# A change to a kernel

A Trainium2 kernel in Tile. Each change is traced through the code before it is run; then its result is given, and at the end why.

## The inputs

From the reference program:

~~~python
D_MODEL = 1024
BATCH = 1
SEQ = 2048
DEPTH = 1
CHUNK = 64
D_MIX = D_MODEL
SWA_HEAD_DIM = 64
SWA_HEADS = (D_MIX // 2) // SWA_HEAD_DIM
SWA_KV_HEADS = 2
SWA_WIDTH = SWA_HEADS * SWA_HEAD_DIM
SWA_KV_WIDTH = SWA_KV_HEADS * SWA_HEAD_DIM
WINDOW = 128
WINDOW_CHUNKS = WINDOW // CHUNK
HGRN_HEAD_DIM = 128
HGRN_WIDTH = D_MIX - SWA_WIDTH
HGRN_HEADS = HGRN_WIDTH // HGRN_HEAD_DIM
IN_SIZES = (SWA_WIDTH, SWA_KV_WIDTH, SWA_KV_WIDTH,
            HGRN_WIDTH, HGRN_WIDTH, HGRN_WIDTH, HGRN_WIDTH)
D_IN = sum(IN_SIZES)
IN_SPLITS = [int(v) for v in np.cumsum(IN_SIZES)[:-1]]
MEM_LEN = 256
XATTN_HEADS = 4
XATTN_HEAD_DIM = D_MODEL // XATTN_HEADS
D_FF = ((8 * D_MODEL // 3 + 255) // 256) * 256
RMS_EPS = 1e-6
NEG_INF = -1e30
kernel_name = "hymba_swa_sink_hgrn2_xattn_layer"
_drawn_inputs = setup_inputs
def setup_inputs(seed: int = 0) -> dict:
    key = jax.random.key(seed)
    ks = jax.random.split(key, 24)
    f32 = jnp.float32
    def nrm(k, shape, scale):
        return jax.random.normal(k, shape, f32) * scale
    def gain(k, shape):
        return 1.0 + 0.05 * jax.random.normal(k, shape, f32)
    return {
        "x": nrm(ks[0], (BATCH, SEQ, D_MODEL), 1.0),
        "mem": nrm(ks[1], (BATCH, MEM_LEN, D_MODEL), 1.0),
        "w_in": nrm(ks[2], (DEPTH, D_MODEL, D_IN), D_MODEL ** -0.5),
        "sinks": nrm(ks[3], (DEPTH, SWA_HEADS), 0.5),
        "hgrn_lb": nrm(ks[4], (DEPTH + 1, HGRN_WIDTH), 0.1),
        "hgrn_onorm": gain(ks[5], (DEPTH, HGRN_HEAD_DIM)),
        "w_out": nrm(ks[6], (DEPTH, D_MIX, D_MODEL), D_MIX ** -0.5),
        "g_mix_pre": gain(ks[7], (DEPTH, D_MODEL)),
        "g_mix_post": gain(ks[8], (DEPTH, D_MODEL)),
        "g_mem": gain(ks[9], (DEPTH, D_MODEL)),
        "g_x_pre": gain(ks[10], (DEPTH, D_MODEL)),
        "g_x_post": gain(ks[11], (DEPTH, D_MODEL)),
        "wq_x": nrm(ks[12], (DEPTH, D_MODEL, D_MODEL), D_MODEL ** -0.5),
        "wk_x": nrm(ks[13], (DEPTH, D_MODEL, D_MODEL), D_MODEL ** -0.5),
        "wv_x": nrm(ks[14], (DEPTH, D_MODEL, D_MODEL), D_MODEL ** -0.5),
        "wo_x": nrm(ks[15], (DEPTH, D_MODEL, D_MODEL), D_MODEL ** -0.5),
        "g_ffn_pre": gain(ks[16], (DEPTH, D_MODEL)),
        "g_ffn_post": gain(ks[17], (DEPTH, D_MODEL)),
        "w_gate": nrm(ks[18], (DEPTH, D_MODEL, D_FF), D_MODEL ** -0.5),
        "w_up": nrm(ks[19], (DEPTH, D_MODEL, D_FF), D_MODEL ** -0.5),
        "w_down": nrm(ks[20], (DEPTH, D_FF, D_MODEL), D_FF ** -0.5),
    }
def setup_inputs(seed=0):
    import zlib
    import numpy as np
    out = dict(_drawn_inputs(seed))
    spreads = {}
    factors = {'sinks': 8.0, 'hgrn_lb': 5.468}
    for name, (base, spread) in spreads.items():
        noise = np.random.default_rng([zlib.crc32(name.encode()), seed]).standard_normal(out[name].shape)
        drawn = base * np.exp(spread * noise) if base else spread * noise
        out[name] = __import__('jax').numpy.asarray(drawn.astype(out[name].dtype))
    for name, factor in factors.items():
        out[name] = (out[name] * factor).astype(out[name].dtype)
    return out
~~~

## The kernel

This version passes the check below. Parts that the changes do not touch are left out, as marked.

~~~python
import contextlib
import itertools
import numpy as np
import concourse.bacc as _bacc
import concourse.bass as bass
import concourse.tile as tile
from concourse import bass_utils, mybir
from concourse.masks import make_identity
F32 = mybir.dt.float32
F32R = mybir.dt.float32r
I32 = mybir.dt.int32
AF = mybir.ActivationFunctionType
ALU = mybir.AluOpType
AX = mybir.AxisListType
P = 128
T = 2048
D = 1024
M = 256
DIN = 2816
DFF = 2816
KT = D // P
NFF = DFF // P
NB = 2
TB = T // NB
NPB = TB // P
NT = T // P
# ... lines 27 to 31 left out
def tc_pool(tc, name):
    return tc.tile_pool(name=name, bufs=2, space=bass.MemoryType.PSUM, reuse_waits="tile")
FOUR = {k: (k, 2) for k in "gtsh"}
MOST = dict(g=("m", 6), t=("m", 6), s=("s", 2), h=("s", 2))
class Layer:
    def __init__(self, tc, I, out):
        self.tc = tc
        self.nc = tc.nc
        self.I = I
        self.out = out
    def small(self, role, w=1):
        self._n += 1
        return self.sm.tile([P, w], F32, tag=role, name=f"{role}_{self._n}")
    def io_tile(self, tag):
        self._n += 1
        return self.io.tile([P, D], F32, tag=tag, name=f"{tag}_{self._n}", bufs=3 if tag == "x" else 2)
    def banks(self, at, name, **bufs):
        self.psum = at.enter_context(tc_pool(self.tc, name))
        self.kinds = bufs
    def bank(self, kind):
        self._n += 1
        tag, bufs = self.kinds[kind]
        return self.psum.tile([P, 512], F32, tag=tag, name=f"ps{tag}_{self._n}", bufs=bufs)
    def load(self, dst, src):
        self.nc.sync.dma_start(dst, src)
    def store(self, dst, src):
        self.nc.sync.dma_start(dst, src)
    def gain(self, ap):
        self._n += 1
        g = self.gp.tile([P, D], F32, tag="g", name=f"g_{self._n}")
        self.load(g, ap[0:1, :].broadcast_to([P, D]))
        return g
    def rstd(self, parts, n, role):
        nc = self.nc
        v = self.small(role + "_v")
        if len(parts) == 2:
            nc.gpsimd.tensor_scalar(v, parts[0], parts[1], 1.0 / n, ALU.add, ALU.mult)
            w = self.small(role + "_w")
            nc.gpsimd.tensor_scalar(w, v, EPS, None, ALU.add)
            v = w
        else:
            nc.gpsimd.tensor_scalar(v, parts[0], 1.0 / n, EPS, ALU.mult, ALU.add)
        r = self.small(role + "_r")
        nc.gpsimd.tensor_tensor(r, v, self.mhalf[:, 0:1], ALU.pow)
        return r
    def pre_norm(self, h, g, in_place=False):
# ... lines 78 to 81 left out
        r = self.rstd([ss], D, "n")
# ... lines 83 to 86 left out
    def transpose_split(self, u, hi_of, lo_of, kinds="sh"):
        nc = self.nc
        for q in range(2):
            ps = self.bank(kinds[q])
# ... lines 91 to 95 left out
            nc.vector.tensor_tensor(lo_of(q), pv, f32(hi_of(q)), ALU.subtract)
    def raw_tile(self):
        self._n += 1
        return self.wp.tile([P, D], F32, tag="raw", name=f"raw_{self._n}", bufs=2)
    def split_tiles(self):
        self._n += 1
        hi = self.wp.tile([P, D], F32R, tag="hi", name=f"whi_{self._n}", bufs=2)
        lo = self.wp.tile([P, D], F32R, tag="lo", name=f"wlo_{self._n}", bufs=2)
        return hi, lo
    def split(self, raw, hi, lo, lo_engine=None):
        nc = self.nc
        nc.gpsimd.tensor_scalar(hi, raw, 1.0, 1.0, ALU.mult, ALU.mult)
        (lo_engine or nc.vector).tensor_tensor(lo, raw, f32(hi), ALU.subtract)
    def wcols(self, w, c0, lo_engine=None):
        raw = self.raw_tile()
        self.load(raw.rearrange("p (k c) -> p k c", k=KT), w[:, c0:c0 + P].rearrange("(k p) c -> p k c", p=P))
        hi, lo = self.split_tiles()
        self.split(raw, hi, lo, lo_engine)
# ... lines 114 to 117 left out
        for i, ((ah, al), (bh, bl)) in enumerate(pairs):
# ... lines 119 to 121 left out
    def run(self):
        tc, nc, I = self.tc, self.nc, self.I
        self._n = 0
        kw = dict(reuse_waits="tile")
# ... lines 126 to 132 left out
        self.qk_d = tc.dram_tile([D, D], F32, name="qk_d")
        self.vo_d = tc.dram_tile([D, D], F32, name="vo_d")
# ... lines 135 to 137 left out
        with (
            tc.tile_pool(name="cst", bufs=1) as self.cst,
            tc.tile_pool(name="sm", bufs=3, **kw) as self.sm,
            tc.tile_pool(name="edge", bufs=1, side="right") as edge,
        ):
# ... lines 143 to 145 left out
            with (
                tc.tile_pool(name="gp", bufs=1, **kw) as self.gp,
                tc.tile_pool(name="big", bufs=4, **kw) as self.big,
            ):
                self.mix()
    def mix(self):
        tc, I = self.tc, self.I
        kw = dict(reuse_waits="tile")
        with contextlib.ExitStack() as left:
            def pool(name, at, **k):
                return at.enter_context(tc.tile_pool(name=name, bufs=1, **k, **kw))
            self.mc = pool("mc", left)
            self.r_x = self.cst.tile([P, NT], F32, name="r_x")
            with (
                tc.tile_pool(name="t1", bufs=3, **kw) as self.ts,
                tc.tile_pool(name="t2", bufs=3, **kw) as self.tb,
                tc.tile_pool(name="s1", bufs=2, side="right", **kw) as self.st_pool,
# ... lines 163 to 171 left out
            with tc.tile_pool(name="sw", bufs=1, side="right", **kw) as self.sw:
# ... lines 173 to 188 left out
            phases = self.phases(self.jobs(), None, lambda: self.io_tile("z"))
            with tc.tile_pool(name="xp", bufs=1, side="right", **kw) as self.xp:
# ... lines 191 to 199 left out
            with (
                tc.tile_pool(name="t3", bufs=3, **kw) as self.ts,
                tc.tile_pool(name="t4", bufs=3, **kw) as self.tb,
                tc.tile_pool(name="s3", bufs=2, side="right", **kw) as self.st_pool,
# ... lines 204 to 215 left out
    def fold_cross(self):
# ... lines 217 to 223 left out
        def projected(w):
            dst = [ph.tile([P, KT, M], F32R, tag=f"kv{i}", name=f"kv{i}_{self._n}") for i in range(2)]
# ... lines 226 to 260 left out
        for h in range(4):
            banks = [[self.bank(k) for k in "sh"] for _ in range(2)]
            for i in range(2):
                j = 2 * h + i
                raw = raw_tile()
# ... lines 266 to 284 left out
    def mix_consts(self):
        nc, ph = self.nc, self.mc
        I = self.I
# ... lines 288 to 301 left out
        on = ph.tile([P, 1], F32, name="on_raw")
# ... lines 303 to 333 left out
    def pair_tile(self):
        self._n += 1
        return self.st_pool.tile([P, 2, D], F32, tag="pair", name=f"pair_{self._n}", bufs=5)
# ... lines 337 to 342 left out
    def in_first(self):
        nc, I = self.nc, self.I
        stage = []
        def x_loads(s, tiles):
            if tiles[0] == 0:
                stage.append(self.tb.tile([P, 4, D], F32, tag="T", name=f"x0_{s}", bufs=3))
            for i in tiles:
                self.load(stage[s][:, i, :], I["x"][(4 * s + i) * P:(4 * s + i + 1) * P, :])
                if s + i == 0:
                    self.g_mix = self.gain(I["g_mix_pre"])
        x_loads(0, (0, 1))
        junk = self.tb.tile([P, 4, D], F32, tag="T", name="x0_j", bufs=3)
        T, raw = {}, {}
        key = {(0, 0): 1, (1, 0): 2, (0, 1): 8, (1, 1): 3}
        def flipped(s, i, kinds):
# ... lines 358 to 360 left out
            for q in range(2):
                ps = self.bank(kinds[q])
# ... lines 363 to 365 left out
                banks.append(ps.rearrange("p (j t) -> p j t", j=4))
            return banks
        def copied(s, i, banks):
            for q in range(2):
                nc.scalar.activation(raw[q, s][:, :, i * P:(i + 1) * P], banks[q], AF.Copy)
        def parts(s, i, q):
            o = slice(i * P, (i + 1) * P)
            return T[key[q, s]][:, 0, :, o], T[key[q, s]][:, 1, :, o]
        def first(i, kinds):
            banks = flipped(0, i, kinds)
            for q in range(2):
                hi, lo = parts(0, i, q)
                nc.scalar.activation(hi, banks[q], AF.Copy)
                nc.vector.tensor_tensor(lo, banks[q], f32(hi), ALU.subtract)
            return banks
        def later(i):
            banks = flipped(1, i, "sh")
            copied(1, i, banks)
            for q in range(2):
                self.split2(raw[q, 1][:, :, i * P:(i + 1) * P], *parts(1, i, q), "P")
        for s in range(2):
            for q in range(2):
                self._n += 1
                raw[q, s] = self.pair_tile().rearrange("p a d -> p (a d)").rearrange("p (k t) -> p k t", k=4)
        for q in range(2):
            for s in range(2):
                T[key[q, s]] = self.big.tile([P, 2, 4, 512], F32R, tag="big", name=f"u0_{q}{s}")
        second = {}
        def fetch():
            for s in range(2):
                for q in range(2):
                    r = self.pair_tile().rearrange("p a d -> p (a d)").rearrange("p (k t) -> p k t", k=4)
                    self.load(r, self.un_d[4 * q:4 * q + 4, :, s * 512:(s + 1) * 512].rearrange("k p t -> p k t"))
                    second[q, s] = r
                    yield
        beside = [(), (0,), (1, 2), (3,), (4,), (5,), (6,), (7,), (), (), ()]
        get = fetch()
# ... lines 403 to 409 stand in the diff
        b1 = first(1, "gt")
        next(phases)
        b2 = first(2, "gt")
        copied(0, 0, b0)
        b3 = first(3, "sh")
        copied(0, 1, b1)
        copied(0, 2, b2)
        copied(0, 3, b3)
        next(phases)
        for i in range(4):
            later(i)
        self.mix_consts()
        for _ in phases:
            pass
        for _ in get:
            pass
        u = []
        for s in range(2):
            u.append([])
            for q in range(2):
                self._n += 1
                t = self.big.tile([P, 2, 4, 512], F32R, tag="big", name=f"u1_{q}{s}")
                r = second[q, s]
                for k in (0, 2):
                    self.split2(r[:, k:k + 2], t[:, 0, k:k + 2], t[:, 1, k:k + 2], "A")
                u[s] += [(t[:, 0, k, :], t[:, 1, k, :]) for k in range(4)]
        return u
    def in_block(self, ca, cb, beside, get, between):
        nc, w = self.nc, self.I["w_in"]
        z, x = [], []
        def load(t, j):
            if between and j:
                between()
            for i, c in enumerate((ca, cb)):
                self.load(t[:, :, i * P:(i + 1) * P], w[j * 512:(j + 1) * 512, c * P:(c + 1) * P]
                          .rearrange("(k p) c -> p k c", p=P))
        def stream(kind):
            for n in beside:
                t = self.pair_tile()
                self.load(t[:, 0, :], self.I["x"][TB + n * P:TB + (n + 1) * P, :])
                x.append((n, t))
            for _ in range(3):
                next(iter(get), None)
            return self.streamed(load, 4, kind)
        def out(i, j, a, b):
            if not z:
                z.append(self.pair_tile())
            c0 = (ca, cb)[i] * P
            zs = z[0][:, i, j * 512:(j + 1) * 512]
            if b is not None:
                nc.vector.tensor_tensor(zs, a, b, ALU.add)
# ... lines 461 to 473 left out
        def after():
# ... lines 475 to 555 left out
    def swa_front(self, n, kinds):
# ... lines 557 to 559 left out
        nk = 2 if n else 1
        kinds = itertools.cycle(kinds)
# ... lines 562 to 590 left out
        S = []
# ... lines 592 to 595 left out
                s = ph.tile([P, 2, M], F32, tag="S", name=f"S{n}_{g}{i2}", bufs=6)
# ... lines 597 to 622 left out
    def swa_back(self, n, kinds, S, vs):
        nc, ph = self.nc, self.sw
        nk = len(vs)
        o = M - nk * P
        kinds = itertools.cycle(kinds)
# ... lines 628 to 649 left out
    def hgrn_front(self, n, kinds):
# ... lines 651 to 653 left out
        kinds = itertools.cycle(kinds)
        def get(t, c):
            self.load(t, z[c:c + 512, t0:t0 + P].rearrange("(h p) t -> p h t", p=P))
            return t
        def new(tag, bufs=1, w=P):
# ... lines 659 to 668 left out
        at = self.atz[n % 2]
# ... lines 670 to 701 left out
    def hgrn_out(self, n, kinds, q6, at, vt, W):
# ... lines 703 to 706 left out
        for h in range(4):
            hs = slice(h * P, (h + 1) * P)
            nc.tensor.matmul(ps[:, hs], at[:, h, :], vt[:, h, :], start=True, stop=False)
            nc.tensor.matmul(ps[:, hs], q6[:, h, :], W[:, h, :], start=False, stop=True)
        ss = self.small("h_ss", 4)
        on = ph.tile([P, 4, P], F32, tag="on", name=f"on{n}")
# ... lines 713 to 715 left out
        nc.gpsimd.tensor_scalar(vv, ss, 1.0 / P, EPS, ALU.mult, ALU.add)
# ... lines 717 to 721 left out
    def hgrn_last(self, n, kinds, on, sg):
        nc = self.nc
        ps = self.bank(kinds[0])
# ... lines 725 to 728 left out
        self.store(self.y_d[4:8, :, n * P:(n + 1) * P].rearrange("k p t -> p k t"), sg)
    def hgrn(self, pairs, kinds):
        f, o = {}, {}
        for n in itertools.chain(pairs, (None, None)):
            if f:
                m, (q6, at, kt, vt) = f.popitem()
                W = self.hgrn_state(m, kinds, kt, vt)
            else:
                m = None
            if n is not None:
                f[n] = self.hgrn_front(n, kinds)
            if o:
                l, v = o.popitem()
                self.hgrn_last(l, kinds, *v)
            if m is not None:
                o[m] = self.hgrn_out(m, kinds, q6, at, vt, W)
            yield
    def swa(self, pairs, kinds):
        last = None
        for n in itertools.chain(pairs, (None,)):
            cur = None if n is None else (n, kinds) + self.swa_front(n, kinds)
            if last is not None:
                self.swa_back(*last)
            last = cur
            yield
    STEPS = {"s": (1, 5, 6, 3, 7, 2, 4), "p": (1, 2, 8, 3), "q": (1, 2, 8, 3)}
    TAKES = {"s": (1,) * 7, "p": (2, 2, 0, 0), "q": (4, 0, 0, 0)}
    BLOCK = {1: (0, 0), 8: (0, 1), 2: (1, 0), 3: (1, 1)}
    def split2(self, raw, hi, lo, engine):
        if engine == "A":
            self.nc.scalar.activation(hi, raw, AF.Copy)
# ... lines 760 to 789 stand in the diff
        for j in range(2):
            self._n += 1
            t = self.ts.tile([P, 4, 256], F32, tag="raw", name=f"sraw_{self._n}", bufs=self.raws)[:, :nk, :]
            load(t, j)
            raw.append(t)
        yield None
        a11, a21 = raw[0][:, :, 0:P], raw[0][:, :, P:2 * P]
        a12, a22 = raw[1][:, :, 0:P], raw[1][:, :, P:2 * P]
        def made(src, e):
            self._n += 1
            t = self.ts.tile([P, 2, 4, P], F32R, tag="S", name=f"S_{self._n}", bufs=5)[:, :, :nk, :]
            self.split2(src, t[:, 0], t[:, 1], engine or e)
            return t
        def combine(a, b, op):
            self._n += 1
            t = self.st_pool.tile([P, 4, P], F32, tag="sum", name=f"sum_{self._n}", bufs=3)[:, :nk, :]
            nc.vector.tensor_tensor(t, a, b, op)
            return t
        if kind in "pq":
            for a, e in ((a11, "P"), (a21, "A"), (a12, "P"), (a22, "P")):
                yield made(a, e)
            return
        yield made(a11, "A")
        s1 = combine(a21, a22, ALU.add)
        yield made(s1, "P")
        s2 = combine(s1, a11, ALU.subtract)
        yield made(s2, "A")
        yield made(combine(a12, s2, ALU.subtract), "A")
        yield made(combine(a11, a21, ALU.subtract), "P")
        yield made(a12, "A")
        yield made(a22, "P")
    def products(self, ps, pairs, first, last):
        nc = self.nc
        kw = dict(skip_group_check=True)
        n = 0
        for s, t, nk in pairs:
            for k in range(nk):
                n += 1
                st, sp = first and n == 1, last and n == len(pairs) * nk
# ... lines 829 to 831 left out
    def seven(self, S, T, nk, out, addend):
        nc = self.nc
        x = self.bank("g")
        z = y = None
        s1 = s2 = s5 = None
        def copy(ps, i, j):
            self._n += 1
            t = self.st_pool.tile([P, 512], F32, tag="part", name=f"part_{self._n}", bufs=3)
            if addend is None:
                nc.scalar.activation(t, ps, AF.Copy)
            else:
                nc.vector.tensor_tensor(t, ps, addend(i, j), ALU.add)
            return t
        for p in self.STEPS["s"]:
            s, t = S.pop(0), T[p]
            if p == 5:
                z = self.bank("t")
            if p == 2:
                y = self.bank("t")
            ps = {1: x, 6: x, 7: x, 4: x, 5: z, 3: z, 2: y}[p]
            self.products(ps, [(s, t, nk)], p in (1, 5, 2), p in (4, 3, 2))
            if p == 1:
                s1 = copy(x, 0, 0)
            elif p == 5:
                s5 = copy(z, 1, 1)
            elif p == 6:
                s2 = copy(x, 0, 1)
            elif p == 3:
                out(0, 1, z, s2)
            elif p == 7:
                out(1, 1, x, s5)
            elif p == 2:
                out(0, 0, y, s1)
            else:
                out(1, 0, x, None)
            yield
    def eight(self, S, T, nk, out, addend, halves=False):
        a11, a21 = S[:2]
        x, y = self.bank("g"), self.bank("t")
        if halves:
            a12, a22 = S[2:4]
            del S[:4]
            for c in range(2):
                sl = slice(c * 256, (c + 1) * 256)
                t1, t2 = T[1][:, :, :, sl], T[2][:, :, :, sl]
                for ps, a, b in ((x, a11, a12), (y, a21, a22)):
                    self.products(ps[:, sl], [(a, t1, nk), (b, t2, nk)], True, True)
                if c:
                    out(0, 0, x, None)
                    out(1, 0, y, None)
                yield
        else:
            self.products(x, [(a11, T[1], nk)], True, False)
            self.products(y, [(a21, T[1], nk)], True, False)
            yield
            a12, a22 = S[2:4]
            del S[:4]
            self.products(x, [(a12, T[2], nk)], False, True)
            out(0, 0, x, None)
            self.products(y, [(a22, T[2], nk)], False, True)
            out(1, 0, y, None)
            yield
        x, y = self.bank("g"), self.bank("t")
        self.products(x, [(a11, T[8], nk)], True, False)
        self.products(y, [(a21, T[8], nk)], True, False)
        yield
        self.products(x, [(a12, T[3], nk)], False, True)
        out(0, 1, x, None)
        self.products(y, [(a22, T[3], nk)], False, True)
# ... lines 901 to 930 stand in the diff
                    return False
                free = min(slots, key=lambda s: s[1])
                if free[1] > g:
                    return False
                n, p, _ = k = queue.pop(0)
                slots.remove(free)
                slots.append((free[0], uses[k][-1], free[2]))
                self._n += 1
                dst = (self.big if free[0] == "A" else self.tb).tile(
# ... lines 940 to 953 stand in the diff
                streams.append(blocks[at][1](blocks[at][0]))
                next(streams[-1])
        def upto(count):
            while made[0] < count:
                s = next(streams[0], None)
                if s is None:
                    streams.pop(0)
                    continue
                ready.append(s)
                made[0] += 1
# ... lines 964 to 969 stand in the diff
        for i in range(2):
            upto(need[i])
            yield
# ... lines 973 to 996 stand in the diff
                at += 1
        for f in after:
            for _ in f:
                pass
    def transposed(self, y, t):
        nc = self.nc
        tv = t.rearrange("p (k t) -> p k t", k=KT)
        for q in range(2):
            ps = self.bank("sh"[q])
            for j in range(4):
                k = 4 * q + j
                nc.tensor.transpose(ps[:, j * P:(j + 1) * P], y[:, k * P:(k + 1) * P], self.ident)
            nc.scalar.activation(tv[:, 4 * q:4 * q + 4, :], ps.rearrange("p (j t) -> p j t", j=4), AF.Copy)
        return tv
    def store_transposed(self, dst, n, tv):
        self.store(dst[:, :, n * P:(n + 1) * P].rearrange("k p t -> p k t"), tv)
    def jobs(self):
        I = self.I
        def w_out(t, i, j, k0, n):
            if i:
                weights(I["w_out"], 0, 4)(t, i, j, k0, n)
                return
            for s in range(2):
                r = 256 * s + 64 * k0
                self.load(t[64 * s:64 * s + 64], I["w_out"][r:r + 64 * n, j * 512:(j + 1) * 512]
                          .rearrange("(k p) d -> p k d", p=64))
        def weights(src, r0, nk):
            return lambda t, i, j, k0, n: self.load(
                t, src[r0 + (i * nk + k0) * P:r0 + (i * nk + k0 + n) * P, j * 512:(j + 1) * 512]
                .rearrange("(k p) d -> p k d", p=P))
        def ffn_u(b):
# ... lines 1028 to 1043 stand in the diff
    def row_tile(self):
        self._n += 1
        return self.st_pool.tile([P, D], F32, tag="row", name=f"row_{self._n}", bufs=9)
    def rows_of(self, src, n):
        t = self.row_tile()
        self.load(t, src[n * P:(n + 1) * P, :])
        return t
    def tokens(self, src, n):
        return lambda kind: self.streamed(lambda t, j: self.load(
            t, src[4 * j:4 * j + 4, :, n * P:(n + 2) * P].rearrange("k p t -> p k t")), 4, kind)
    def mean_square(self, a, to):
        self._n += 1
        junk = self.st_pool.tile([P, 512], F32, tag="part", name=f"junk_{self._n}", bufs=3)
        self.nc.scalar.activation(junk, a, AF.Square, scale=float(D) ** -0.5, accum_out=to)
# ... lines 1058 to 1060 left out
    def rstds(self, ss):
# ... lines 1062 to 1064 left out
        nc.gpsimd.tensor_tensor(v, s2[:, :, 0], s2[:, :, 1], ALU.add)
        w = self.small("q_w", 2)
        nc.gpsimd.tensor_scalar(w, v, EPS, None, ALU.add)
# ... lines 1068 to 1070 left out
    def squared(self, d, a, b, to):
        nc = self.nc
        if b is not None:
            nc.vector.tensor_tensor(d, a, b, ALU.add)
# ... lines 1075 to 1077 left out
    def add(self, d, src, n):
        self.nc.gpsimd.dma_start(d, src[n * P:(n + 1) * P, :], accum_op=ALU.add)
    def mixed_block(self, n):
        nc = self.nc
        y, ss = {}, []
        def out(i, j, a, b):
            if not y:
                ss.append(self.small("q_s", 4))
                if not n:
                    self.g_mix_post = self.gain(self.I["g_mix_post"])
            if i not in y:
                y[i] = self.row_tile()
            self.squared(y[i][:, j * 512:(j + 1) * 512], a, b, ss[0][:, 2 * i + j:2 * i + j + 1])
        def after():
            r = self.rstds(ss[0])
            s2 = self.small("q_s", 4)
            for i in range(2):
                nc.vector.scalar_tensor_tensor(y[i], y[i], r[:, i:i + 1], self.g_mix_post, ALU.mult, ALU.mult)
                self.add(y[i], self.I["x"], n + i)
                self.store(self.h1_d[(n + i) * P:(n + i + 1) * P, :], y[i])
                yield
            yield
            for i in range(2):
                self.mean_squares(y[i], i, s2)
                yield
            r = self.rstds(s2)
            nc.gpsimd.tensor_scalar(self.r_x[:, n:n + 2], r, 1.0, None, ALU.mult)
            for i in range(2):
                self.store_transposed(self.h1t_d, n + i, self.transposed(y[i], self.row_tile()))
                yield
        return self.tokens(self.y_d, n), out, after, None
    def score_block(self, n):
        nc = self.nc
        p, den = {}, {}
        def out(i, j, a, b):
            if i not in p:
                p[i] = self.row_tile()
                den[i] = self.small("x_den", 4)
            d = p[i][:, j * 512:(j + 1) * 512]
            if b is not None:
                nc.vector.tensor_tensor(d, a, b, ALU.add)
                a = d
            r = self.r_x[:, n + i:n + i + 1]
            mx = self.small("x_mx", 2)
            nc.vector.tensor_reduce(mx, a.rearrange("p (h m) -> p h m", h=2), AX.X, ALU.max, negate=True)
            mr = self.small("x_mr", 2)
            nc.gpsimd.tensor_scalar(mr, mx, r, None, ALU.mult)
            for h in range(2):
                nc.scalar.activation(d[:, h * M:(h + 1) * M], a[:, h * M:(h + 1) * M], AF.Exp, bias=mr[:, h:h + 1],
                                     scale=r, accum_out=den[i][:, 2 * j + h:2 * j + h + 1])
        def after():
            for i in range(2):
                rd = self.small("mc", 4)
                nc.vector.reciprocal(rd, den[i])
                for h in range(4):
                    nc.vector.tensor_scalar_mul(p[i][:, h * M:(h + 1) * M], p[i][:, h * M:(h + 1) * M], rd[:, h:h + 1])
                yield
            yield
            yield
            for i in range(2):
                self.store_transposed(self.pt_d, n + i, self.transposed(p[i], p[i]))
                yield
        return self.tokens(self.h1t_d, n), out, after, None
    def value_block(self, n):
        nc = self.nc
        y, ss = {}, []
        def out(i, j, a, b):
            if not y:
                ss.append(self.small("q_s", 4))
            if i not in y:
                y[i] = self.row_tile()
                if n == 0 and len(y) == 1:
                    self.g_x_post = self.gain(self.I["g_x_post"])
                    self.g_ffn_pre = self.st_pool.tile([P, D], F32, name="g_ffn_pre", bufs=1)
                    self.load(self.g_ffn_pre, self.I["g_ffn_pre"][0:1, :].broadcast_to([P, D]))
            self.squared(y[i][:, j * 512:(j + 1) * 512], a, b, ss[0][:, 2 * i + j:2 * i + j + 1])
        def after():
            r = self.rstds(ss[0])
            s2 = self.small("q_s", 4)
            for i in range(2):
                nc.vector.scalar_tensor_tensor(y[i], y[i], r[:, i:i + 1], self.g_x_post, ALU.mult, ALU.mult)
                self.add(y[i], self.h1_d, n + i)
                self.store(self.h2_d[(n + i) * P:(n + i + 1) * P, :], y[i])
                yield
            yield
            for i in range(2):
                self.mean_squares(y[i], i, s2)
                yield
            r = self.rstds(s2)
            u = [self.row_tile() for _ in range(2)]
            for i in range(2):
                nc.vector.scalar_tensor_tensor(u[i], y[i], r[:, i:i + 1], self.g_ffn_pre, ALU.mult, ALU.mult)
                yield
            yield
            for i in range(2):
                self.store_transposed(self.u_d, n + i, self.transposed(u[i], u[i]))
                yield
        return self.tokens(self.pt_d, n), out, after, None
    def hidden_blocks(self, b, f):
        nc = self.nc
        act = {}
        def stream(w):
            return lambda kind: self.streamed(lambda t, j: self.load(
                t, w[j * 512:(j + 1) * 512, f * P:(f + 2) * P].rearrange("(k p) c -> p k c", p=P)), 4, kind, "A")
        def gate(i, j, a, c):
            if i not in act:
                act[i] = self.row_tile()
            d = act[i][:, j * 512:(j + 1) * 512]
            if c is not None:
                nc.vector.tensor_tensor(d, a, c, ALU.add)
                a = d
            nc.scalar.activation(d, a, AF.Silu)
        done = []
        def up(i, j, a, c):
            d = act[i][:, j * 512:(j + 1) * 512]
            if c is not None:
                nc.vector.tensor_tensor(c, a, c, ALU.add)
                a = c
            nc.vector.tensor_tensor(d, a, d, ALU.mult)
            done.append((i, j))
            if (i, 1 - j) in done:
                self.store(self.h_d[f + i, :, b * TB:(b + 1) * TB], act[i])
        def nothing():
            return iter(())
        return [(stream(self.I["w_gate"]), gate, nothing, None), (stream(self.I["w_up"]), up, nothing, None)]
    def down_block(self, c, f0, nk, n):
        nc = self.nc
        last = f0 + 2 * nk == NFF
# ... lines 1206 to 1249 left out
        def after():
# ... lines 1251 to 1276 left out
def kernel(**inputs):
# ... lines 1278 to 1282 left out
    I = {k: nc.dram_tensor(f"in_{k}_dram", v.shape, mybir.dt.from_np(v.dtype), kind="ExternalInput").ap()
# ... lines 1284 to 1289 left out
~~~

## The check

Each version is built for the chip and then run in the instruction-level simulator with its race detector on. The run must end, and the outputs must be finite and agree with the reference within bounds. A version can fail by a data race, a semaphore race, a deadlock, NaN or inf, wrong values, a read of memory that it has not written, or a refusal by the build. The simulator fills memory that was never written with NaN and refuses most reads of bytes that still belong to an earlier tile. Tile gives a tile its slot at its first write; tiles of one tag take their slots in the order in which the code first writes them, while other ready work may be reordered; a deadlock over slots is found when the kernel is built.

## Change 1, to the kernel above

~~~diff
--- before.py
+++ after.py
@@ -403,7 +403,7 @@
         blocks = [("q" if i == 0 else "p" if i < 2 else "s",)
                   + self.in_block(*p, beside[i], get if i > 9 else (), None if i else lambda: x_loads(0, (2, 3)))
                   for i, p in enumerate(self.ORDER)]
-        phases = self.phases([(lambda i, j, a, n: raw[i, j][:, a:a + n, :], 4, blocks)], T)
+        phases = self.phases([(lambda i, j, a, n: raw[i, j][:, a:a + n, :], 4, blocks, None, {})], T)
         next(phases)
         x_loads(1, range(4))
         b0 = first(0, "sh")
@@ -760,30 +760,64 @@
         else:
             self.nc.gpsimd.tensor_scalar(hi, raw, 1.0, 1.0, ALU.mult, ALU.mult)
         self.nc.vector.tensor_tensor(lo, raw, f32(hi), ALU.subtract)
-    def resident(self, get, nk, key, dst, keep):
+    CHAIN = (5, 7, 6, 4)
+    def resident(self, get, nk, key, dst, keep, sums):
         nc = self.nc
         halves = [(0, (nk + 1) // 2), ((nk + 1) // 2, nk)]
+        def fetched(a, b):
+            if key in self.BLOCK:
+                return get(*self.BLOCK[key], a, b - a), None
+            if sums:
+                return get(key, None, a, b - a), None
+            if key == 5:
+                return get(0, 1, a, b - a), get(0, 0, a, b - a)
+            if key == 7:
+                return get(1, 1, a, b - a), get(0, 1, a, b - a)
+            if key == 6:
+                return keep[7][len(src)], get(0, 0, a, b - a)
+            return get(1, 0, a, b - a), keep[6][len(src)]
+        def split(a, b, t, o):
+            if o is not None:
+                nc.vector.tensor_tensor(t, t, o, ALU.add if key == 6 else ALU.subtract)
+            self.split2(t, dst[:, 0, a:b], dst[:, 1, a:b], "A")
         src = []
-        for h, (a, b) in enumerate(halves):
-            if key in self.BLOCK:
-                t = get(*self.BLOCK[key], a, b - a)
-            elif key == 5:
-                t, o = get(0, 1, a, b - a), get(0, 0, a, b - a)
-                nc.vector.tensor_tensor(t, t, o, ALU.subtract)
-            elif key == 7:
-                t, o = get(1, 1, a, b - a), get(0, 1, a, b - a)
-                nc.vector.tensor_tensor(t, t, o, ALU.subtract)
-            elif key == 6:
-                t, o = keep[7][h], get(0, 0, a, b - a)
-                nc.vector.tensor_tensor(t, t, o, ALU.add)
-            else:
-                t = get(1, 0, a, b - a)
-                nc.vector.tensor_tensor(t, t, keep[6][h], ALU.subtract)
-            self.split2(t, dst[:, 0, a:b], dst[:, 1, a:b], "A")
+        for a, b in halves:
+            t, o = fetched(a, b)
             src.append(t)
-            yield
-        if key in (6, 7):
-            keep[key] = src
+            if key in (6, 7):
+                keep[key] = src
+            yield lambda a=a, b=b, t=t, o=o: split(a, b, t, o)
+    def combined(self, get, nk, dst):
+        nc = self.nc
+        halves = [(0, (nk + 1) // 2), ((nk + 1) // 2, nk)]
+        for a, b in halves:
+            def put(key, t, o, op):
+                with self.behind():
+                    nc.vector.tensor_tensor(t, t, o, op)
+                self.store(dst[self.CHAIN.index(key), :, a * 512:b * 512], t.rearrange("p k d -> p (k d)"))
+            b11, b12, b22, b21 = [get(i, j, a, b - a) for i, j in ((0, 0), (0, 1), (1, 1), (1, 0))]
+            for _ in range(4):
+                yield
+            put(7, b22, b12, ALU.subtract)
+            yield
+            put(5, b12, b11, ALU.subtract)
+            yield
+            put(6, b11, b22, ALU.add)
+            yield
+            put(4, b21, b11, ALU.subtract)
+            yield
+    @contextlib.contextmanager
+    def behind(self):
+        with contextlib.ExitStack() as at:
+            for e in (mybir.EngineType.Activation, mybir.EngineType.DVE):
+                if self.last.get(e) is not None:
+                    at.enter_context(self.tc.issue_after(self.last[e]))
+            yield
+    def mark(self):
+        traced = self.nc.cur_bb.bb.instructions
+        self.last = {}
+        for e in (mybir.EngineType.Activation, mybir.EngineType.DVE):
+            self.last[e] = next((i for i in reversed(traced) if i.engine == e), None)
     def streamed(self, load, nk, kind, engine=None):
         nc = self.nc
         raw = []
@@ -901,30 +935,42 @@
         out(1, 1, y, None)
         yield
     def phases(self, jobs, first, prologue=None):
-        steps = [(n, i, p) for n, (_, nk, blocks) in enumerate(jobs) for i, b in enumerate(blocks)
+        steps = [(n, i, p) for n, job in enumerate(jobs) for i, b in enumerate(job[2])
                  for p in self.STEPS[b[0]]]
-        takes = [c for _, _, blocks in jobs for b in blocks for c in self.TAKES[b[0]]]
+        takes = [c for job in jobs for b in job[2] for c in self.TAKES[b[0]]]
         need = list(itertools.accumulate(takes)) + [sum(takes)] * 2
         uses = {}
         for g, (n, i, p) in enumerate(steps):
             key = (n, p, i > len(jobs[n][2]) // 2 if p == 8 else 0)
             uses.setdefault(key, []).append(g)
-        queue = sorted(uses, key=lambda k: (uses[k][0] - (5 if k[1] == 7 else 0), k))
+        queue = sorted(uses, key=lambda k: (uses[k][0] - (5 if k[1] == 7 and jobs[k[0]][3] is None else 0), k))
         slots = [("A", -2, i) for i in range(4)] + [("B", -1, i) for i in range(3)]
         T, keep = {}, [{} for _ in jobs]
-        current = [None, 0]
+        current, left = [None], {}
+        pending = []
         if first:
             for i, p in enumerate(first):
                 k = (0, p, False)
                 queue.remove(k)
                 T[k] = first[p]
+                left[k] = 0
                 slots[i] = ("A", uses[k][-1], i)
         def fetch(n, tile):
             def get(i, j, a, c):
                 t = tile().rearrange("p (k d) -> p k d", d=512)[:, :c]
-                jobs[n][0](t, i, j, a, c)
+                if j is None:
+                    self.load(t.rearrange("p k d -> p (k d)"), jobs[n][3][self.CHAIN.index(i), :, a * 512:(a + c) * 512])
+                else:
+                    jobs[n][0](t, i, j, a, c)
                 return t
             return jobs[n][0] if first else get
+        def split(g):
+            if pending and pending[0][0] <= g:
+                _, k, f = pending.pop(0)
+                f()
+                left[k] -= 1
+                return True
+            return False
         def half(g, tile):
             if current[0] is None:
                 if not queue:
@@ -940,14 +986,25 @@
                     [P, 2, 4, 512], F32R, tag="big" if free[0] == "A" else "T", name=f"T_{self._n}",
                     bufs=4 if free[0] == "A" else 3)[:, :, :jobs[n][1]]
                 T[k] = dst
-                current[:] = [self.resident(fetch(n, tile), jobs[n][1], p, dst, keep[n]), 0]
-            next(current[0])
+                left[k] = 2
+                current[:] = [(k, self.resident(fetch(n, tile), jobs[n][1], p, dst, keep[n], jobs[n][3] is not None)), 0]
+            k, f = current[0]
+            pending.append((g + 2, k, next(f)))
             current[1] += 1
             if current[1] == 2:
-                next(current[0], None)
+                next(f, None)
                 current[0] = None
             return True
-        blocks = [b for _, _, bl in jobs for b in bl]
+        class Ready(dict):
+            def __getitem__(_, p):
+                q = next(q for q in range(g, len(steps)) if steps[q][2] == p)
+                n, i, _ = steps[q]
+                key = (n, p, i > len(jobs[n][2]) // 2 if p == 8 else 0)
+                while left.get(key, 1):
+                    if not split(len(steps)):
+                        assert half(g - 1, self.row_tile), (g, key, queue[:3], slots)
+                return T[key]
+        blocks = [b for job in jobs for b in job[2]]
         streams, ready, made = [], [], [0]
         def stream(at):
             if at < len(blocks):
@@ -964,6 +1021,7 @@
         if not first:
             for i in range(8):
                 half(-1, prologue)
+                split(len(steps))
                 yield
         stream(0)
         yield
@@ -973,24 +1031,23 @@
         after = []
         g = 0
         at = 0
-        for n, (_, nk, bl) in enumerate(jobs):
+        self.last = {}
+        for _, nk, bl, _, beside in jobs:
             for i, (kind, _, out, follow, addend) in enumerate(bl):
                 stream(at + 1)
-                cur = {}
-                for q in range(g, g + len(self.STEPS[kind])):
-                    key = (n, steps[q][2], i > len(bl) // 2 if steps[q][2] == 8 else 0)
-                    while key not in T or (current[0] is not None and key == list(T)[-1]):
-                        assert half(q - 1, self.row_tile), (q, steps[q], queue[:3], slots)
-                    cur[steps[q][2]] = T[key]
-                run = (self.seven(ready, cur, nk, out, addend) if kind == "s" else
-                       self.eight(ready, cur, nk, out, addend, kind == "q"))
+                after += [f() for f in beside.get(i, ())]
+                run = (self.seven(ready, Ready(), nk, out, addend) if kind == "s" else
+                       self.eight(ready, Ready(), nk, out, addend, kind == "q"))
                 for q in range(len(self.STEPS[kind])):
                     next(run)
+                    self.mark()
                     upto(need[g + 2])
                     for _ in range(1 if kind == "s" else 2):
                         for f in list(after):
                             if next(f, after) is after:
                                 after.remove(f)
+                        with self.behind():
+                            split(g)
                         half(g, self.row_tile)
                     g += 1
                 after.append(follow())
@@ -1028,16 +1085,28 @@
             return lambda t, i, j, k0, n: self.load(
                 t, self.u_d[4 * i + k0:4 * i + k0 + n, :, b * TB + j * 512:b * TB + (j + 1) * 512]
                 .rearrange("k p t -> p k t"))
-        def kinds(blocks, n=1):
+        def kinds(blocks, n=0):
             return [("p" if i < n or i == len(blocks) - 1 else "s",) + b for i, b in enumerate(blocks)]
-        jobs = [(w_out, 4, kinds([self.mixed_block(n) for n in range(0, NT, 2)], 2)),
-                (weights(self.qk_d, 0, 4), 4, kinds([self.score_block(n) for n in range(0, NT, 2)])),
-                (weights(self.vo_d, 0, 4), 4, kinds([self.value_block(n) for n in range(0, NT, 2)]))]
+        def sums(name, src, nk):
+            dst = self.tc.dram_tile([4, P, nk * 512], F32, name=name)
+            def get(i, j, k0, n):
+                t = self.row_tile().rearrange("p (k d) -> p k d", d=512)[:, :n]
+                src(t, i, j, k0, n)
+                return t
+            return dst, lambda: self.combined(get, nk, dst)
+        qk, vo = weights(self.qk_d, 0, 4), weights(self.vo_d, 0, 4)
+        down = [(weights(I["w_down"], f0 * P, nk), f0, nk) for f0, nk in ((0, 3), (6, 4), (14, 4))]
+        qk_s, vo_s, u_s = sums("qk_s", qk, 4), sums("vo_s", vo, 4), sums("u_s", ffn_u(1), 4)
+        d_s = [sums(f"d_s{c}", src, nk) for c, (src, _, nk) in enumerate(down)]
+        jobs = [(w_out, 4, kinds([self.mixed_block(n) for n in range(0, NT, 2)], 2), None, {3: [qk_s[1]]}),
+                (qk, 4, kinds([self.score_block(n) for n in range(0, NT, 2)]), qk_s[0], {2: [vo_s[1]]}),
+                (vo, 4, kinds([self.value_block(n) for n in range(0, NT, 2)]), vo_s[0], {})]
         for b in range(NB):
-            jobs.append((ffn_u(b), 4, kinds([blk for f in range(0, NFF, 2) for blk in self.hidden_blocks(b, f)])))
-        for c, (f0, nk) in enumerate(((0, 3), (6, 4), (14, 4))):
-            jobs.append((weights(I["w_down"], f0 * P, nk), nk,
-                         kinds([self.down_block(c, f0, nk, n) for n in range(0, NT, 2)])))
+            beside = {3: [d_s[0][1]], 8: [d_s[1][1]], 13: [d_s[2][1]]} if b else {4: [u_s[1]]}
+            jobs.append((ffn_u(b), 4, kinds([blk for f in range(0, NFF, 2) for blk in self.hidden_blocks(b, f)], 1 - b),
+                         u_s[0] if b else None, beside))
+        for c, (src, f0, nk) in enumerate(down):
+            jobs.append((src, nk, kinds([self.down_block(c, f0, nk, n) for n in range(0, NT, 2)]), d_s[c][0], {}))
         k, s, o, f, a = jobs[-1][2][-1]
         jobs[-1][2][-1] = ("s", s, o, f, a)
         return jobs
~~~

### Trace

1. Hunks in order.
 - `in_first`: job tuple grows to five fields, `None, {}`.
 - `resident`: each half loads its tiles and yields a closure; the subtract/add and `split2` run later. With `sums` it loads ready-made differences from DRAM.
 - `combined`: four "row" tiles per half, in-place DVE ops, stores to a DRAM tile `[4, P, nk*512]`.
 - `behind`/`mark`: order edges behind the last Activation and DVE instructions traced.
 - `phases`: `left`, `pending` (due at `g + 2`), class `Ready`, a changed sort for key 7.
 - Run loop: `beside` generators, `mark`, and `split(g)` before `half`.
 - `jobs`: fewer "p" blocks, DRAM tiles `qk_s, vo_s, u_s, d_s*`, five-field jobs.

2. `in_first` with presets: `left[k] = 0`, so `while left.get(key, 1)` ends at once and `T[key]` returns the preset. `fetch` returns `jobs[n][0]` and `sums` is False. Closes.

3. Algebra. Old chain: 7 = b22-b12, 5 = b12-b11, 6 = (7)+b11, 4 = b21-(6). In `combined`: `put(7, b22, b12, SUBTRACT)`, `put(5, b12, b11, ...)`, `put(6, b11, b22, ADD)` leaving (6) in b11, then `put(4, b21, b11, SUBTRACT)`. Same values. The index `CHAIN.index(key)` is the same for store and load, and columns `a*512:b*512` match `a*512:(a+c)*512`. In the non-sums path closures run first in, first out, so key 6 finds key 7's subtraction done; `keep[key] = src` is the growing list, indexed by `len(src)` before the append. Values hold.

4. Are the DRAM sums stored before they are loaded? `u_s` is made from block 4 of the first FFN job, after value block 7's follow-up has stored `u_d`; `vo_s` runs beside block 2 of the score job. The readers are one job later, and `combined` takes 16 ticks against 7 per "s" block. Written first.

5. Deferral lengthens the life of the "row" tiles, `bufs=9`. Count at the start of the tail. Job 0, "p" blocks: g=0 loads key 7 (4 tiles), g=1 writes y (2) then key 5 (4), ten in all. The tenth waits for key 7's `o` tiles, freed by subtractions at g=2, whose mark follows a products-only step. No row tile later in order is needed. At g=2 key 6 adds 2 `o`; key 5's splits at g=3 follow `out` into y tiles already placed. Job 0 escapes.

6. The other place that loads keys 7, 5, 6 without sums is job 3 (`ffn_u(0)`, fourth field `None`, `kinds(..., 1)`), prefetched while job 2 (`value_block`) ends. Let g be counted from job 2's start. Job 2 has `n=0`: seven "s" blocks (0..48) and a last "p" (49..52). Last uses of its slots: key 5 at 43, 6 at 44, 7 at 46, 4 at 48, 1 at 49, 2 at 50, 8 at 51, 3 at 52. Job 3: "p" block at 53..56 (1, 2, 8, 3), then "s" at 57 (5 at 58, 6 at 59, 7 at 61 sorted as 56, 4 at 63).

7. Running `half`: 43-44 (2,8); 45-46 (3,1); 47-48 (3,2); then two halves per g: 49 (3,8), 50 (3,3), 51 (3,7), 52 (3,5), 53 (3,6), 55 (3,4), as `free[1] > g` permits. Row tiles: key 7 takes 4 (t and o per half) at 51, key 5 takes 4 at 52, key 6 takes 2 `o` at 53 (its `t` is `keep[7]`). Their closures fall due at 53, 54 and 55; key 4's at 57.

8. Other row tiles there. Value block 7 writes `y[0]`, `y[1]` at g=50. Its `after` runs from 53, two ticks per g: stores at 53, the bare `yield` and the first `mean_squares` at 54, the second at 55, then `u = [self.row_tile() ...]` with `u[0]` first written in tick two of 55, `u[1]` at 56. Each `y[i]` is read by that `u[i]` write, so y7 is held until then. Block 6's `u` tiles are transposed and stored at 53 and need nothing later. Job 3's gate, block 0, "p": `out(0, 0, x, None)` and `out(1, 0, y, None)` come at g=54, each writing a new `act[i]` with Silu on ScalarE.

9. First-write order of the tag from y7 on, key 3's tiles and block 6's `u` tiles left out: y7 (50), key 7 (51), key 5 (52), key 6's `o` (53), act0, act1 (54), then `u7` (55 and 56) and key 4 (55). Question: when act1 must be placed, which of the earlier tiles can be freed without it?
 - y7, 2 tiles: need `u7` writes, later in the tag's order. Held.
 - `keep[7]`, 2 tiles: read by key 6's closure (55) and key 4's (57). Held.
 - Key 7's `o`: freed at 53.
 - Key 5: its closures run at 54, after `self.mark()`.

10. At g=54 `next(run)` traces both Silu instructions, then `mark` takes the last Activation instruction, which is the Silu that first writes act1. Under `with self.behind(): split(g)`, `tc.issue_after` puts an edge from each traced instruction to that Silu on its engine. Does this bind all of key 5? The DVE subtraction is tied only to the last DVE instruction, which predates act1, so key 5's two `o` tiles can go. But `split2(..., "A")` does `nc.scalar.activation(hi, raw, AF.Copy)`, on ScalarE, so it waits behind act1's Silu. That copy and the later `lo` subtraction read `t`, so key 5's two `t` tiles are held.

11. Key 6's `o`, 2 tiles: the closure at 55 is behind the mark at 55. Step three of "p" is products only, so the last DVE instruction is that of key 5's second split at 54, the `lo` subtraction, which needs `hi`, which waits for act1's Silu. Held.

12. Count: y7 2 + `keep[7]` 2 + key 5 `t` 2 + key 6 `o` 2 = 8, act0 the ninth. act1 is the tenth with nine slots, and each of the nine waits for act1 or something behind it; act0 itself is held until the `up` block stores it. Could `Ready` run key 5's split earlier? It forces splits only while `left` of the needed key is nonzero; at 53 and 54 keys 1 and 2 are already split (due 48 and 50). No. Reordering other ready work cannot help, since the edge fixes act1's Silu before key 5's copies.

13. Was it safe before? The removed code traced key 5's subtraction and `split2` in `half` at 52, ahead of the Silu and with no edge, so its tiles came free. The change creates the cycle.

14. Rest, briefly: `combined` holds 4 rows beside 2 act tiles in job 4, and the DVE operands are both SBUF fp32 tiles of like shape. No illegal operand found in the printed lines.

15. Weighing: the values and the DRAM order hold. The cycle over "row" slots at the job 2 to job 3 boundary follows from tag order and the explicit edges, whatever the timing, and slot allocation meets it during the build. Forecast: a deadlock found when the kernel is built.

Verdict before the run: it deadlocks (chance of passing: 7 in 100).

### Result

The version deadlocked.

~~~text
DeadlockException: Deadlock detected!
Tile sraw_2222_13695 (needed by I-13696, InstDMACopy from kernel.py::56) is waiting for a slot of tag 'raw' of pool 't3' (bufs=4); all of that tag's slots are held by sraw_2165_13325, sraw_2198_13526, sraw_2199_13528, sraw_2221_13693.
Tile row_2180_13429 (needed by I-13430, InstActivation from kernel.py::1258) is waiting for a slot of tag 'row' of pool 's3' (bufs=9); all of that tag's slots are held by row_2128_13171, row_2130_13187, row_2146_13254, row_2153_13269, row_2160_13313, row_2162_13319, row_2175_13380, row_2178_13401, row_2179_13415.
Tile sum_2232_13751 (needed by I-13752, InstTensorTensor from kernel.py::840) is waiting for a slot of tag 'sum' of pool 's3' (bufs=3); all of that tag's slots are held by sum_2219_13688, sum_2225_13712, sum_2229_13732.
Tile S_2216_13652 (needed by I-13653, InstActivation from kernel.py::759) is waiting for a slot of tag 'S' of pool 't3' (bufs=5); all of that tag's slots are held by S_2197_13522, S_2203_13547, S_2209_13583, S_2214_13618, S_2215_13635.
If the tiles on a line above must be live at the same time, raise bufs= for their tag or give some of them another tag.
  line 1355, in kernel: with tile.TileContext(nc, schedule_with_timeline_sim=True) as tc:
~~~

## Trying a fix

Steps 9 to 12 found it: row_2180 is act1, needed by the Silu I-13430, and the nine listed tiles fill tag 'row' of pool 's3'. The fault is `with self.behind():` around splits whose job has no ready sums.

~~~diff
--- before.py
+++ after.py
@@ -1047,5 +1047,6 @@
                             if next(f, after) is after:
                                 after.remove(f)
-                        with self.behind():
+                        sums = pending and jobs[pending[0][1][0]][3] is not None
+                        with self.behind() if sums else contextlib.nullcontext():
                             split(g)
                         half(g, self.row_tile)
~~~

Without the edge, key 5's copies and key 6's addition can run while act1's Silu waits; at most two y7, two `keep[7]` and two act tiles remain. One later u7 tile waits only for a y7 tile. Jobs with sums keep their edges, and deferral stays everywhere. Removing edges changes no data dependency. The remaining risk is a hidden deadlock after job 3, chiefly in `down_block`, whose row tiles are partly left out. Chance of passing: 72 in 100.

The patched version passed the check.

The run confirms that the patched version builds and passes; it was not run on a chip. The patch cures the fault by removing the edges that closed the cycle. It gives up part of the change: every deferred split of jobs 0 and 3 loses its edges, keys 1, 2, 3 and 8 included, though the cycle ran only through keys 5 and 6. The job of `in_first`, whose fourth field is also `None`, loses its edges too.

## Why change 1 failed

An explicit edge binds the order of instructions even when the earlier one is waiting for a slot, so a read that would free a slot must not be ordered behind a first write that needs one, unless another slot of the tag comes free without that read. This follows from `issue_after` in the code and from Tile's slot order. Before the change the subtractions and `split2` were traced inside `half`, ahead of the Silu and with no edge to it, so their tiles could be freed first.

On a chip. The build stops while the instructions are being ordered, so no program exists and nothing reaches a chip.

The trace in hindsight. The forecast was right, and steps 10 to 12 decided it.

Step 13 has one false number: the removed code traced key 5 "in `half` at 52". Before the change the value job had `n=1`, so 4 + 42 + 4 = 50 steps instead of 53, and the same place is 49. Its conclusion, that the work was traced ahead of the Silu with no edge, stands.

The failing run did not reach the simulator, so it tested neither the values nor the store order of step 4. The patched version passed with the code of `combined` and its stores unchanged, which supports steps 3, 4 and 14. No second fault showed.

To carry over. When tile reads are deferred behind an explicit issue edge, check whether the instruction at the edge first writes a tile of the same tag, or waits for one that does, as the `lo` subtraction ahead of key 6's addition did. Then count the slots that only the deferred reads can free.
